# A change to a kernel

A Trainium2 kernel in Tile for eight cores. Each change is traced through the code before it is run; then its result is given, and at the end why.

## The inputs

From the reference program:

~~~python
D_MODEL = 2048
BATCH = 1
SEQ = 256
DEPTH = 2
GRID_W = 64
N_MIXERS = 2
HEAD_DIM = 128
A_HEADS = 16
A_KV_HEADS = 4
ROPE_THETA = 10000.0
A_Q_BLOCK = 128
A_QKV_WIDTH = (A_HEADS + 2 * A_KV_HEADS) * HEAD_DIM
B_GROUPS = ((128, 1), (512, 4), (2048, 16))
B_HEADS_PER_GROUP = 8
B_Q_BLOCK = 64
B_WIDTH = len(B_GROUPS) * B_HEADS_PER_GROUP * HEAD_DIM
B_QKV_WIDTH = 3 * B_WIDTH
REL_BUCKETS = 32
REL_MAX_DISTANCE = 1024
D_FF = 5632
CONV_WIDTH = 3
EPS = 1e-6
NEG_INF = -1e30
N_A_LAYERS = (DEPTH + 1) // 2
N_B_LAYERS = DEPTH // 2
kernel_name = "hybrid_axial_gqa_dilated_convffn_encoder"
_drawn_inputs = setup_float32
def setup_float32(seed: int = 0) -> dict:
    key = jax.random.key(0)
    ks = jax.random.split(key, 16)
    f32 = jnp.float32
    nrm = lambda k, shape, sc: jax.random.normal(k, shape, f32) * sc
    return {
        "x": jax.random.normal(ks[0], (BATCH, SEQ, D_MODEL), f32),
        "a_w_qkv": nrm(ks[1], (N_A_LAYERS, D_MODEL, A_QKV_WIDTH), D_MODEL ** -0.5),
        "a_w_o": nrm(ks[2], (N_A_LAYERS, A_HEADS * HEAD_DIM, D_MODEL), (A_HEADS * HEAD_DIM) ** -0.5),
        "a_q_gain": 1.0 + nrm(ks[3], (N_A_LAYERS, HEAD_DIM), 0.02),
        "a_k_gain": 1.0 + nrm(ks[4], (N_A_LAYERS, HEAD_DIM), 0.02),
        "b_w_qkv": nrm(ks[5], (N_B_LAYERS, D_MODEL, B_QKV_WIDTH), D_MODEL ** -0.5),
        "b_w_o": nrm(ks[6], (N_B_LAYERS, B_WIDTH, D_MODEL), B_WIDTH ** -0.5),
        "rel_bias": nrm(ks[7], (REL_BUCKETS, len(B_GROUPS) * B_HEADS_PER_GROUP), 0.5),
        "mix_norm": 1.0 + nrm(ks[8], (DEPTH, D_MODEL), 0.02),
        "ffn_norm": 1.0 + nrm(ks[9], (DEPTH, D_MODEL), 0.02),
        "w_up": nrm(ks[10], (DEPTH, D_MODEL, 2 * D_FF), D_MODEL ** -0.5),
        "conv_w": nrm(ks[11], (DEPTH, CONV_WIDTH, 2 * D_FF), CONV_WIDTH ** -0.5),
        "conv_b": nrm(ks[12], (DEPTH, 2 * D_FF), 0.01),
        "w_down": nrm(ks[13], (DEPTH, D_FF, D_MODEL), D_FF ** -0.5),
        "final_norm": 1.0 + nrm(ks[14], (D_MODEL,), 0.02),
    }
def setup_float32(seed=0):
    import zlib
    import numpy as np
    out = dict(_drawn_inputs(seed))
    spreads = {}
    factors = {'a_q_gain': 8.0,
     'a_k_gain': 8.0,
     'mix_norm': 8.0,
     'conv_b': 5.507,
     'final_norm': 21.625,
     'ffn_norm': 4.929,
     'rel_bias': 3.565}
    for name, (base, spread) in spreads.items():
        noise = np.random.default_rng([zlib.crc32(name.encode()), seed]).standard_normal(out[name].shape)
        drawn = base * np.exp(spread * noise) if base else spread * noise
        out[name] = __import__('jax').numpy.asarray(drawn.astype(out[name].dtype))
    for name, factor in factors.items():
        out[name] = (out[name] * factor).astype(out[name].dtype)
    return out
def setup_inputs():
    return {k: jnp.asarray(v).astype(jnp.bfloat16) for k, v in setup_float32(0).items()}
~~~

## The kernel

This version passes the check below.

~~~python
import math
import ml_dtypes
import numpy as np
import concourse.bass as bass
from concourse import mybir
BF = mybir.dt.bfloat16
F32 = mybir.dt.float32
F16 = mybir.dt.float16
I32 = mybir.dt.int32
ALU = mybir.AluOpType
ACTF = mybir.ActivationFunctionType
AX = mybir.AxisListType
G8 = [list(range(8))]
ALL = ("core_a", "core_b", "hbm")
EPS = 1e-6
SCALE = 128 ** -0.5
NEG = -1e30
FF = 704
def input_shard_spec():
    return {
        "a_w_o": (None, None, ALL),
        "b_w_o": (None, None, ALL),
        "w_down": (None, ALL, None),
        "ffn_norm": (None, ALL),
        "final_norm": (ALL,),
    }
def _bf(a):
    return np.ascontiguousarray(np.asarray(a, np.float32).astype(ml_dtypes.bfloat16))
def _bucket(rel):
    nb, max_exact = 16, 8
    base = np.where(rel > 0, nb, 0)
    n = np.abs(rel)
    nf = np.maximum(n, 1).astype(np.float32)
    large = max_exact + (
        np.log(nf / np.float32(max_exact)) / np.float32(math.log(1024 / max_exact)) * np.float32(nb - max_exact)
    ).astype(np.int32)
    large = np.minimum(large, nb - 1)
    return base + np.where(n < max_exact, n, large)
def _rope_tables():
    pos = np.arange(256)
    inv = (10000.0 ** (-np.arange(32, dtype=np.float64) / 32)).astype(np.float32)
    rows = (pos // 64).astype(np.float32)[:, None] * inv[None]
    cols = (pos % 64).astype(np.float32)[:, None] * inv[None]
    t = [np.cos(rows), np.cos(cols), np.sin(rows), np.sin(cols), -np.sin(rows), -np.sin(cols)]
    return np.stack(t, axis=1).astype(np.float32)
def kernel(tc, ins, outs):
    nc = tc.nc
    out = outs[0]
    ident_np = np.eye(128)
    c_ident = nc.inline_tensor(_bf(np.stack([ident_np, ident_np[::-1]], axis=1)), name="c_ident")
    c_rope = nc.inline_tensor(np.ascontiguousarray(_rope_tables().reshape(2, 128, 6, 32).transpose(1, 0, 2, 3)), name="c_rope")
    delta = np.arange(511) - 255
    oh = np.zeros((32, 512), np.float32)
    oh[_bucket(delta), np.arange(511)] = 1.0
    c_oh = nc.inline_tensor(_bf(oh), name="c_oh")
    mk = np.full((24, 512), NEG, np.float32)
    for g, dil in enumerate((1, 4, 16)):
        ok = (np.abs(delta) <= 64 * dil) & (delta % dil == 0)
        mk[g * 8:(g + 1) * 8, :511][:, ok] = 0.0
    c_mask = nc.inline_tensor(mk, name="c_mask")
    with tc.sbuf_pool(name="const", bufs=1) as cp, tc.sbuf_pool(name="wts", bufs=1) as wp, \
            tc.sbuf_pool(name="big", bufs=1) as bp, tc.sbuf_pool(name="work", bufs=2) as kp, \
            tc.psum_pool(name="ps", bufs=7) as pp, tc.psum_pool(name="pw", bufs=1) as pw, \
            tc.tile_pool(name="dr", bufs=1, space=bass.MemoryType.DRAM) as dp:
        def bank(shape=(128, 512), dt=F32, name="bk"):
            return pp.tile(list(shape), dt, name=name, tag="bk")
        chain = []
        def after(inst, on, why):
            tc.add_manual_dep(inst.ins, on.ins.name, mybir.DependencyInfo(mybir.DependencyClass.Sync, mybir.DependencyReason.DATA), reason=why)
        def load(out_, in_, depth=3):
            d = nc.sync.dma_start(out=out_, in_=in_)
            if len(chain) >= depth:
                after(d, chain[-depth], "pace")
            chain.append(d)
            return d
        gates = {}
        def opens(name, inst):
            for d in gates.pop(name, []):
                after(d, inst, name)
        ordered = tc.manual_schedule(engines={mybir.EngineType.PE, mybir.EngineType.DVE, mybir.EngineType.Activation, mybir.EngineType.SP})
        ordered.__enter__()
        x_sb = [bp.tile([128, 2048], BF, name=f"x_sb{t}", tag=("A", "A2")[t]) for t in range(2)]
        ident = cp.tile([128, 2, 128], BF, name="ident")
        idb = ident[:, 0, :]
        flip = ident[:, 1, :]
        grow0 = cp.tile([16, 128], BF, name="grow0")
        grow = cp.tile([8, 128], BF, name="grow")
        rope = bp.tile([128, 2, 6, 32], F32, name="rope", tag="oy0")
        gqk = cp.tile([128, 2, 128], BF, name="gqk")
        nc.sync.dma_start(out=x_sb[0][:], in_=ins["x"][0, 0:128, :])
        pid = nc.sync.partition_id()
        nc.scalar.dma_start(out=ident[:], in_=c_ident[:, :, :])
        nc.scalar.dma_start(out=grow0[:], in_=ins["mix_norm"][0, :].rearrange("(k p) -> k p", p=128))
        identf = cp.tile([128, 128], F32, name="identf")
        wqa = wp.tile([128, 16, 512], BF, name="wqa", tag="wqa")
        aq = ins["a_w_qkv"]
        kv = pid // 2
        chunks = ((0, 4), (4, 8), (8, 12), (12, 14), (14, 16))
        for c, (k0, k1) in enumerate(chunks):
            rows = slice(k0 * 128, k1 * 128)
            ks = slice(k0, k1)
            nc.sync.dma_start(out=wqa[:, ks, 0:256], in_=aq[0, rows, bass.ds(pid * 256, 256)].rearrange("(k p) c -> p k c", p=128))
            nc.sync.dma_start(out=wqa[:, ks, 256:384], in_=aq[0, rows, bass.ds(kv * 128 + 2048, 128)].rearrange("(k p) c -> p k c", p=128))
            nc.sync.dma_start(out=wqa[:, ks, 384:512], in_=aq[0, rows, bass.ds(kv * 128 + 2560, 128)].rearrange("(k p) c -> p k c", p=128))
            if c == 0:
                nc.sync.dma_start(out=x_sb[1][:], in_=ins["x"][0, 128:256, :])
            if c == 2:
                nc.sync.dma_start(out=gqk[:, 0, :], in_=ins["a_q_gain"][0, :].partition_broadcast(128))
                nc.sync.dma_start(out=gqk[:, 1, :], in_=ins["a_k_gain"][0, :].partition_broadcast(128))
                nc.sync.dma_start(out=rope[:], in_=c_rope[:, :, :, :])
        def small(out_, in_):
            nc.sync.dma_start(out=out_, in_=in_)
        xres = cp.tile([128, 2, 256], BF, name="xres")
        small(xres[:], ins["x"][0, :, bass.ds(pid * 256, 256)].rearrange("(t p) c -> p t c", p=128))
        small(grow[0:4, :], ins["ffn_norm"][:, :].rearrange("l (k p) -> (l k) p", p=128))
        small(grow[4:6, :], ins["mix_norm"][1, bass.ds(pid * 256, 256)].rearrange("(k p) -> k p", p=128))
        gfin = cp.tile([128, 256], BF, name="gfin")
        onesw = bp.tile([128, 512], BF, name="onesw", tag="warm")
        nc.vector.memset(onesw[:], 1.0)
        onesf = cp.tile([128, 128], F32, name="onesf")
        nc.vector.memset(onesf[:], 1.0)
        oneb = cp.tile([128, 1], BF, name="oneb")
        nc.vector.memset(oneb[:], 1.0)
        nhalf = cp.tile([128, 4], F32, name="nhalf")
        nc.vector.memset(nhalf[:], -0.5)
        dummy = cp.tile([128, 1], F32, name="dummy")
        def warm(n, cols=512):
            a = onesw[:, 0:128]
            wbank = pw.tile([128, 512], F32, name="wbank", tag="pw")
            for _ in range(n):
                nc.tensor.matmul(wbank[:, 0:cols], a, onesw[:, 0:cols], start=True, stop=True)
        def preload(func):
            nc.scalar.activation(dummy[:], nhalf[:, 0:1], func)
        idh = cp.tile([128, 128], F16, name="idh")
        nc.vector.tensor_copy(idh[:], idb)
        nc.gpsimd.tensor_copy(identf[:], idb)
        ssx = cp.tile([128, 2], F32, name="ssx")
        junk = bp.tile([128, 2048], BF, name="junk", tag="hx0")
        xT = [bp.tile([128, 16, 128], BF, name=f"xT{t}", tag=("B", "B2")[t]) for t in range(2)]
        wqs = wqa[:].bitcast(F16)
        gTa = cp.tile([128, 16], F32, name="gTa")
        pq = [bank(), bank()]
        def x_in(t):
            nc.scalar.activation(junk[:], x_sb[t][:], ACTF.Square, accum_out=ssx[:, t:t + 1])
            for gk in range(2):
                pt = bank([128, 8, 128], BF)
                for k in range(8):
                    kb = gk * 8 + k
                    nc.tensor.transpose(pt[:, k, :], x_sb[t][:, kb * 128:(kb + 1) * 128], idb)
                nc.vector.tensor_copy(xT[t][:, gk * 8:(gk + 1) * 8, :], pt[:])
        def qkv_mm(c, t):
            for kb in range(*chunks[c]):
                nc.tensor.matmul(pq[t][:], xT[t][:, kb, :], wqs[:, kb, :], start=kb == 0, stop=kb == 15)
        def fold(c):
            for kb in range(*chunks[c]):
                nc.vector.tensor_scalar(wqs[:, kb, :], wqa[:, kb, :], gTa[:, kb:kb + 1], None, ALU.mult)
        preload(ACTF.Exp)
        warm(8)
        x_in(0)
        pg = bank([128, 16], BF)
        nc.tensor.transpose(pg[:], grow0[:], idb[0:16, 0:16])
        nc.vector.tensor_copy(gTa[:], pg[:])
        fold(0)
        warm(5)
        qkv_mm(0, 0)
        x_in(1)
        qkv_mm(0, 1)
        tab = [bp.tile([128, 2, 3, 128], F32, name=f"tab{t}", tag=("act", "qkT")[t]) for t in range(2)]
        def tables(t):
            for hh, gi in ((0, 0), (2, 1)):
                g4 = gqk[:, gi, :].rearrange("p (a b c) -> p a b c", a=2, b=2)
                cv_ = tab[t][:, 0, hh, :].rearrange("p (a b c) -> p a b c", a=2, b=2)
                sv_ = tab[t][:, 1, hh, :].rearrange("p (a b c) -> p a b c", a=2, b=2)
                nc.gpsimd.tensor_tensor(cv_, rope[:, t, 0:2, :].unsqueeze(2).to_broadcast([128, 2, 2, 32]), g4, ALU.mult)
                nc.gpsimd.tensor_tensor(sv_, rope[:, t, 2:6, :].rearrange("p (b a) c -> p a b c", b=2), g4, ALU.mult)
            nc.scalar.copy(tab[t][:, :, 1, :], tab[t][:, :, 0, :])
        rstd = cp.tile([128, 2], F32, name="rstd")
        fold(1)
        for t in range(2):
            qkv_mm(1, t)
        epsv = cp.tile([128, 2], F32, name="epsv")
        nc.vector.tensor_scalar(rstd[:], ssx[:], 1.0 / 2048, EPS, ALU.mult, ALU.add)
        nc.vector.tensor_scalar(epsv[:], rstd[:], EPS, None, ALU.mult)
        nc.gpsimd.tensor_tensor(rstd[:], rstd[:], nhalf[:, 0:2], ALU.pow)
        fold(2)
        qkv_mm(2, 0)
        fold(3)
        qkv_mm(3, 0)
        qkv_mm(2, 1)
        fold(4)
        for t in range(2):
            tables(t)
        qkv_mm(4, 0)
        qkv_mm(3, 1)
        qkv_mm(4, 1)
        stok = cp.tile([128, 2], F32, name="stok")
        sinv = cp.tile([128, 2], F32, name="sinv")
        sbc = cp.tile([128, 256], F32, name="sbc")
        nc.vector.tensor_scalar(stok[:].bitcast(I32), rstd[:].bitcast(I32), 0x7F800000, None, ALU.bitwise_and)
        nc.vector.reciprocal(sinv[:], stok[:])
        dg0 = [kp.tile([128, 128], F32, name="dg") for _ in range(2)]
        for t in range(2):
            nc.vector.tensor_scalar(dg0[t][:], identf[:], stok[:, t:t + 1], None, ALU.mult)
        woa = [bp.tile([128, 8, 256], BF, name=f"woa{i}", tag=("A", "A2")[i]) for i in range(2)]
        crow = cp.tile([88, 128], BF, name="crow")
        cw = ins["conv_w"].rearrange("l t n -> (l t) n")
        cb = ins["conv_b"]
        aux = bp.tile([32, 2048], BF, name="aux", tag="B")
        oh_sb = aux[:, 0:512]
        ln = aux[0:24, 512:1024]
        mask_sb = aux[0:24, 1024:2048].bitcast(F32)
        rb = cp.tile([32, 24], BF, name="rb")
        smalls = []
        for gv in range(2):
            for lt in range(6):
                smalls.append((crow[gv * 30 + lt * 5:gv * 30 + lt * 5 + 5, :], cw[lt, bass.ds(pid * FF + gv * 5632, 640)].rearrange("(c p) -> c p", p=128)))
            smalls.append((crow[60:66, gv * 64:(gv + 1) * 64], cw[:, bass.ds(pid * FF + gv * 5632 + 640, 64)]))
            for l in range(2):
                smalls.append((crow[66 + gv * 10 + l * 5:71 + gv * 10 + l * 5, :], cb[l, bass.ds(pid * FF + gv * 5632, 640)].rearrange("(c p) -> c p", p=128)))
            smalls.append((crow[86:88, gv * 64:(gv + 1) * 64], cb[:, bass.ds(pid * FF + gv * 5632 + 640, 64)]))
        smalls += [(oh_sb, c_oh[:, :]), (mask_sb, c_mask[:, :]), (rb[:], ins["rel_bias"][:, :]), (gfin[:], ins["final_norm"][:].partition_broadcast(128))]
        def some_small(n):
            for _ in range(min(n, len(smalls))):
                small(*smalls.pop(0))
        def load_up(l):
            w = wp.tile([128, 16, 2 * FF], BF, name=f"wup{l}", tag="wup")
            w5 = wp.tile([128, 16, 128], BF, name=f"w5{l}", tag="w5")
            for r in range(8):
                for gv in range(2):
                    d = load(w[:, r * 2:(r + 1) * 2, gv * FF:(gv + 1) * FF],
                         ins["w_up"][l, r * 256:(r + 1) * 256, bass.ds(pid * FF + gv * 5632, FF)].rearrange("(k p) c -> p k c", p=128))
                    n = 2 * r + gv
                    if n >= (8, 8)[l]:
                        gates.setdefault(f"up{l}", []).append(d)
                    elif n >= 4:
                        gates.setdefault(("o0", "y0")[l], []).append(d)
                    some_small(2)
            return w, w5
        def load_down(l):
            w = wp.tile([128, 6, 2048], BF, name=f"wdn{l}", tag="wdn")
            for c in range(5):
                for h in range(2):
                    load(w[:, c, h * 1024:(h + 1) * 1024], ins["w_down"][l, c * 128:(c + 1) * 128, h * 1024:(h + 1) * 1024])
            load(w[0:64, 5, :], ins["w_down"][l, 640:704, :])
            return w
        for i in range(2):
            for h in range(2):
                load(woa[i][:, h * 4:h * 4 + 4], ins["a_w_o"][0, i * 1024 + h * 512:i * 1024 + h * 512 + 512].rearrange("(k p) c -> p k c", p=128))
                some_small(2)
        wup0 = load_up(0)
        some_small(99)
        qT = bp.tile([128, 3, 256], F32, name="qTa", tag="qTa")
        va = cp.tile([128, 2, 128], F16, name="va")
        cs = cp.tile([128, 2, 3], F32, name="cs")
        scq = cp.tile([128, 2, 2], F32, name="scq")
        nscq = cp.tile([128, 2, 2], F32, name="nscq")
        rq = [kp.tile([128, 3, 128], F32, name="t1", tag="wa") for _ in range(2)]
        rt = [kp.tile([128, 3, 128], F32, name="t2", tag="wb") for _ in range(2)]
        ptq = [bank([128, 2, 128], F32) for _ in range(2)]
        ptk = bank([128, 2, 128], F32)
        def head_ssq(t, heads):
            for hh in heads:
                nc.scalar.activation(junk[:, hh * 128:(hh + 1) * 128], pq[t][:, hh * 128:(hh + 1) * 128], ACTF.Square, accum_out=cs[:, t, hh:hh + 1])
        def rope_mul(t, h0, h1):
            n = h1 - h0
            qk = pq[t][:, h0 * 128:h1 * 128]
            nc.vector.tensor_tensor(rq[t][:, h0:h1], qk.rearrange("p (h d) -> p h d", h=n), tab[t][:, 0, h0:h1], ALU.mult)
            t2v = rt[t][:, h0:h1].rearrange("p h (a b c) -> p (h a) b c", a=2, b=2)
            qv = qk.rearrange("p (x b c) -> p x b c", x=2 * n, b=2)
            sgv = tab[t][:, 1, h0:h1].rearrange("p h (a b c) -> p (h a) b c", a=2, b=2)
            for b in range(2):
                nc.vector.tensor_tensor(t2v[:, :, b, :], qv[:, :, 1 - b, :], sgv[:, :, 1 - b, :], ALU.mult)
        def rope_add(t, h0, h1):
            nc.vector.tensor_tensor(rq[t][:, h0:h1], rq[t][:, h0:h1], rt[t][:, h0:h1], ALU.add)
        def head_rstd(h0, h1):
            c = cs[:, :, h0:h1]
            nc.vector.scalar_tensor_tensor(c, c, 1.0 / 128, epsv[:].unsqueeze(2).to_broadcast([128, 2, h1 - h0]), ALU.mult, ALU.add)
            nc.gpsimd.tensor_tensor(c, c, nhalf[:].rearrange("p (t h) -> p t h", t=2)[:, :, 0:h1 - h0], ALU.pow)
        def k_out(t):
            kk = kp.tile([128, 128], F32, name="kk", tag="dg")
            nc.vector.tensor_scalar(kk[:], rq[t][:, 2, :], cs[:, t, 2:3], None, ALU.mult)
            nc.tensor.transpose(ptk[:, t, :], kk[:], identf[:])
        def q_out(t):
            for hh in range(2):
                nc.tensor.transpose(ptq[t][:, hh, :], rq[t][:, hh, :], identf[:])
        def q_copy(t):
            cp_ = nc.scalar.copy if t == 0 else nc.vector.tensor_copy
            cp_(qT[:, 0:2, t * 128:(t + 1) * 128], ptq[t][:, 0:2])
        hres = cp.tile([128, 2, 256], F32, name="hres")
        gT = cp.tile([128, 8], F32, name="gT")
        prx = bank([128, 520], BF)
        prv = prx[:, 0:512].rearrange("p (j t f) -> p j t f", j=2, t=2)
        for t in range(2):
            for j in range(2):
                nc.tensor.transpose(prv[:, j, t, :], xres[:, t, j * 128:(j + 1) * 128], idb)
        nc.tensor.transpose(prx[:, 512:518], grow[0:6, :], idb[0:6, 0:6])
        pb0 = bank([128, 256], F32)
        for t in range(2):
            nc.tensor.matmul(pb0[:, t * 128:(t + 1) * 128], onesf[:], dg0[t][:], start=True, stop=True)
        def v_copy(t):
            nc.scalar.activation(va[:, t, :], pq[t][:, 384:512], ACTF.Copy, scale=rstd[:, t:t + 1])
        head_ssq(0, (2,))
        rope_mul(0, 0, 3)
        head_ssq(1, (2,))
        head_rstd(2, 3)
        rope_add(0, 0, 3)
        head_ssq(0, (0, 1))
        v_copy(0)
        warm(2)
        q_out(0)
        q_copy(0)
        rope_mul(1, 2, 3)
        rope_add(1, 2, 3)
        head_ssq(1, (0, 1))
        warm(1)
        k_out(0)
        k_out(1)
        nc.scalar.copy(qT[:, 2, :], ptk[:].rearrange("p t q -> p (t q)"))
        head_rstd(0, 2)
        nc.scalar.copy(sbc[:], pb0[:])
        nc.scalar.copy(hres[:], prx[:, 0:512].rearrange("p (j n) -> p j n", j=2))
        nc.scalar.copy(gT[:, 0:6], prx[:, 512:518])
        rope_mul(1, 0, 2)
        v_copy(1)
        rope_add(1, 0, 2)
        nc.vector.tensor_scalar(scq[:], cs[:, :, 0:2], SCALE, None, ALU.mult)
        nc.vector.tensor_scalar(nscq[:], scq[:], -1.0, None, ALU.mult)
        def allgather(dst, src, stream):
            with tc.collective(replica_groups=G8, shared_outs=[dst], sems=1, stream=stream) as cc:
                (recv,) = cc.sems
                inc = cc.remote_dma_broadcast_einops(dst, src, remote_sem=recv, repeat="R p f -> S p R f")
                cc.wait_inc(recv, inc, acquire=[dst])
        def alltoall(dst, src, stream):
            with tc.collective(replica_groups=G8, shared_outs=[dst], sems=1, stream=stream) as cc:
                (recv,) = cc.sems
                inc = cc.remote_dma_broadcast_einops(dst, src, remote_sem=recv, rearrange="R p (S f) -> S p R f")
                cc.wait_inc(recv, inc, acquire=[dst])
        psc = [None, None]
        pA = [kp.tile([128, 2, 256], F16, name="pA", tag="wa") for _ in range(2)]
        mxA = cp.tile([128, 2, 2], F32, name="mxA")
        lsA = cp.tile([128, 2, 2], F32, name="lsA")
        pTA = [kp.tile([128, 2, 2, 128], F16, name="pT", tag="wb") for _ in range(2)]
        def a_max(t, hh):
            m = mxA[:, t, hh:hh + 1]
            nc.vector.tensor_reduce(m, psc[t][hh][:], AX.X, ALU.max)
            nc.vector.tensor_tensor(m, m, nscq[:, t, hh:hh + 1], ALU.mult)
            nc.scalar.activation(pA[t][:, hh, :], psc[t][hh][:], ACTF.Exp, bias=m, scale=scq[:, t, hh:hh + 1], accum_out=lsA[:, t, hh:hh + 1])
        def a_norm(t, hh):
            nc.vector.reciprocal(lsA[:, t, hh:hh + 1], lsA[:, t, hh:hh + 1])
            nc.vector.tensor_scalar(pA[t][:, hh, :], pA[t][:, hh, :], lsA[:, t, hh:hh + 1], None, ALU.mult)
        oall = [None, None]
        def a_tail(t):
            a_tail1(t)
            a_tail2(t)
        def a_tail1(t):
            pt = [bank([128, 2, 128], F16) for _ in range(2)]
            for kb in range(2):
                for hh in range(2):
                    nc.tensor.transpose(pt[kb][:, hh, :], pA[t][:, hh, kb * 128:(kb + 1) * 128], idh[:])
            nc.vector.tensor_copy(pTA[t][:, 0], pt[0][:])
            nc.scalar.copy(pTA[t][:, 1], pt[1][:])
        def a_tail2(t):
            po = bank([128, 256], F32)
            for kb in range(2):
                nc.tensor.matmul(po[:], va[:, kb, :], pTA[t][:, kb].rearrange("p h q -> p (h q)"), start=kb == 0, stop=kb == 1)
            osend = kp.tile([128, 256], F16, name="osend", tag="wc")
            opens(f"o{t}", nc.vector.tensor_copy(osend[:], po[:]))
            orecv = bp.tile([128, 8, 256], F16, name=f"oall{t}", tag=f"oy{t}")
            allgather(orecv[:], osend[:], f"s{t}")
            oall[t] = orecv
        def a_scores(t):
            psc[t] = [bank([128, 256], F32) for _ in range(2)]
            for hh in range(2):
                nc.tensor.matmul(psc[t][hh][:], qT[:, hh, t * 128:(t + 1) * 128], qT[:, 2, :], start=True, stop=True)
        a_scores(0)
        q_out(1)
        warm(3)
        a_max(0, 0)
        a_max(0, 1)
        q_copy(1)
        a_scores(1)
        a_norm(0, 0)
        a_norm(0, 1)
        a_tail1(0)
        a_max(1, 0)
        a_tail2(0)
        a_max(1, 1)
        a_norm(1, 0)
        a_norm(1, 1)
        warm(10)
        hx = []
        def wo_a(t, between=None):
            wo_stage(lambda kb: woa[kb // 8][:, kb % 8], oall[t], 2, t, lambda r, m: 2 * r + m, 0, f"s{t + 2}", hx, "up0", between)
        def wo_mm(w, xall, nper, t, kb_of, between=None):
            pha = bank([128, 512], F32)
            ph = [pha[:, 0:128], pw.tile([128, 128], F32, name="phb", tag="pw")[:]]
            for j in range(2):
                nc.tensor.matmul(ph[j], identf[:], hres[:, j, t * 128:(t + 1) * 128], start=True, stop=False)
            for j in range(2):
                n = 0
                for r in range(8):
                    for m in range(nper):
                        nc.tensor.matmul(ph[j], w(kb_of(r, m))[:, j * 128:(j + 1) * 128], xall[:, r, m * 128:(m + 1) * 128],
                                         start=False, stop=n == 8 * nper - 1)
                        n += 1
                if j == 0 and between is not None:
                    between()
            return ph, pha[:, 256:257]
        def wo_stage(w, xall, nper, t, kb_of, gain_col, stream, hd, gate, between=None):
            ph, pss = wo_mm(w, xall, nper, t, kb_of, between)
            steps = wo_rest(ph, pss, t, gain_col, stream, hd, gate)
            next(steps)
            if t == 0:
                next(steps)
            else:
                trail.append(steps)
        trail = []
        def send_hx1():
            next(trail.pop())
        def wo_rest(ph, pss, t, gain_col, stream, hd, gate):
            msg = kp.tile([128, 258], F16, name="msg", tag="msgj0")
            sq = kp.tile([128, 2, 128], BF, name="sq", tag="sqj0")
            ts = slice(t * 128, (t + 1) * 128)
            for j in range(2):
                nc.scalar.activation(sq[:, j, :], ph[j], ACTF.Square)
                nc.vector.scalar_tensor_tensor(msg[:, j * 128:(j + 1) * 128], ph[j], gT[:, gain_col + j:gain_col + j + 1], sbc[:, ts], ALU.mult, ALU.mult)
                nc.vector.tensor_copy(hres[:, j, ts], ph[j])
            yield
            for j in range(2):
                mm = nc.tensor.matmul(pss, sq[:, j, :], oneb[:], start=j == 0, stop=j == 1)
            nc.scalar.copy(msg[:, 256:258].bitcast(F32), pss)
            recv = bp.tile([128, 8, 258], F16, name=f"hx{t}", tag=f"hx{t}")
            allgather(recv[:].bitcast(F32), msg[:].bitcast(F32), stream)
            hd.append(recv)
            yield
        def rstd_row(recv_ssq, dst_row, t):
            nc.vector.tensor_reduce(dst_row, recv_ssq, AX.X, ALU.add)
            nc.vector.tensor_scalar(dst_row, dst_row, 1.0 / 2048, EPS, ALU.mult, ALU.add)
            nc.gpsimd.tensor_tensor(dst_row, dst_row, nhalf[:, 0:1], ALU.pow)
            nc.vector.tensor_tensor(dst_row, dst_row, sinv[:, t:t + 1], ALU.mult)
        def rstd_diag(dst_row):
            dg = kp.tile([128, 128], F32, name="dg")
            nc.vector.tensor_scalar(dg[:], identf[:], dst_row, None, ALU.mult)
            return dg
        def rstd_bc(dg, dst_col):
            pb = bank([128, 128], F32)
            nc.tensor.matmul(pb[:], onesf[:], dg[:], start=True, stop=True)
            nc.scalar.copy(dst_col, pb[:])
        def ssq_view(recv, off):
            return recv[:, :, off:off + 2].bitcast(F32).rearrange("p r o -> p (r o)")
        def up_stage(l, hx, w, hooks):
            rrow = kp.tile([128, 2], F32, name="rrow")
            rbc = kp.tile([128, 256], F32, name="rbc")
            pu = [bank([128, 2, 256], F32) for _ in range(6)]
            def lhs(i, gv, kb):
                if i < 5:
                    return w[0][:, kb, gv * FF + i * 128:gv * FF + (i + 1) * 128]
                return w[1][:, kb, :]
            act = bp.tile([128, 6, 256], F16, name=f"act{l}", tag="act")
            for r in range(8):
                for gv in range(2):
                    nc.vector.tensor_copy(w[1][:, 2 * r:2 * r + 2, gv * 64:(gv + 1) * 64], w[0][:, 2 * r:2 * r + 2, gv * FF + 640:gv * FF + 704])
                if r in hooks:
                    hooks[r]()
                if r == 7:
                    rstd_row(ssq_view(hx[1], 256), rrow[:, 1:2], 1)
                    dgs.append(rstd_diag(rrow[:, 1:2]))
                for i in range(6):
                    for gv in range(2 if i < 5 else 1):
                        for j in range(2):
                            mu = nc.tensor.matmul(pu[i][:, gv, 0:128], lhs(i, gv, 2 * r + j), hx[0][:, r, j * 128:(j + 1) * 128],
                                                  start=r == 0 and j == 0 and gv == 0, stop=r == 7 and j == 1, skip_group_check=True)
                            opens(f"up{l}", mu)
                if r == 1:
                    rstd_row(ssq_view(hx[0], 256), rrow[:, 0:1], 0)
                    dgs = [rstd_diag(rrow[:, 0:1])]
            rstd_bc(dgs[0], rbc[:, 0:128])
            order = (5, 0, 1, 2, 3, 4)
            st = {}
            def wcol(i, gv, tap):
                if i < 5:
                    col = gv * 30 + l * 15 + tap * 5 + i if tap < 3 else 66 + gv * 10 + l * 5 + i
                else:
                    col = 60 + l * 3 + tap if tap < 3 else 86 + l
                return cvT[:, col:col + 1]
            def conv1(i):
                for gv in range(2 if i < 5 else 1):
                    us = kp.tile([128, 256], F32, name=f"us{gv}")
                    nc.vector.tensor_tensor(us[:], pu[i][:, gv, :], rbc[:], ALU.mult)
                    c = kp.tile([128, 256], F32, name=f"cv{gv}", bufs=3)
                    bias = wcol(i, gv, 3) if i == 5 else 0.0
                    nc.scalar.activation(c[:], us[:], ACTF.Identity, bias=bias, scale=wcol(i, gv, 1))
                    d = None
                    if i in (0, 1, 2, 3):
                        d = kp.tile([128, 256], F32, name=f"cd{gv}", tag=("wa", "wb")[gv])
                        nc.scalar.activation(d[:], us[:], ACTF.Identity, scale=wcol(i, gv, 2))
                    st[i, gv] = (us, c, d)
            def conv2(i):
                for gv in range(2 if i < 5 else 1):
                    us, c, d = st[i, gv]
                    nc.vector.scalar_tensor_tensor(c[:, 1:256], us[:, 0:255], wcol(i, gv, 0), c[:, 1:256], ALU.mult, ALU.add)
                    if d is not None:
                        nc.gpsimd.tensor_tensor(c[:, 0:255], c[:, 0:255], d[:, 1:256], ALU.add)
                    else:
                        nc.vector.scalar_tensor_tensor(c[:, 0:255], us[:, 1:256], wcol(i, gv, 2), c[:, 0:255], ALU.mult, ALU.add)
            def silu(i):
                c = st[i, 0][1]
                if i < 5:
                    nc.scalar.activation(c[:], c[:], ACTF.Silu, bias=wcol(i, 0, 3))
                else:
                    nc.scalar.activation(c[0:64, :], c[0:64, :], ACTF.Silu)
                    vl = kp.tile([128, 256], F32, name="vl", tag="wc")
                    nc.scalar.copy(vl[0:64, :], c[64:128, :])
                    st[i, 1] = vl
            def glu(i):
                c = st[i, 0][1]
                if i < 5:
                    nc.vector.scalar_tensor_tensor(act[:, i, :], st[i, 1][1][:], wcol(i, 1, 3), c[:], ALU.add, ALU.mult)
                else:
                    nc.vector.tensor_tensor(act[0:64, 5, :], c[0:64, :], st[i, 1][0:64, :], ALU.mult)
            for n, i in enumerate(order):
                for gv in range(2 if i < 5 else 1):
                    for r in range(8):
                        for j in range(2):
                            nc.tensor.matmul(pu[i][:, gv, 128:256], lhs(i, gv, 2 * r + j), hx[1][:, r, j * 128:(j + 1) * 128],
                                             start=False, stop=r == 7 and j == 1, skip_group_check=True)
                    if n == 0 and gv == 0:
                        rstd_bc(dgs[1], rbc[:, 128:256])
                if n > 1:
                    silu(order[n - 2])
                conv1(i)
                if n > 0:
                    conv2(order[n - 1])
                if n > 1:
                    glu(order[n - 2])
            silu(order[4])
            conv2(order[5])
            glu(order[4])
            silu(order[5])
            glu(order[5])
            return act
        def down_mm(j, act, w, pd, cs_):
            for c in cs_:
                for s_ in range(8):
                    np_ = 64 if c == 5 else 128
                    nc.tensor.matmul(pd[s_ // 2][:, s_ % 2, :], w[0:np_, c, s_ * 256 + j * 128:s_ * 256 + (j + 1) * 128], act[0:np_, c, :],
                                     start=c == 5 and s_ % 2 == 0, stop=c == 4, skip_group_check=True)
        def down_send(l, j, pd):
            snd = bp.tile([128, 8, 256], F16, name=f"snd{l}{j}", tag="B" if j == 0 else "B2")
            for s2 in range(4):
                if s2 % 2 == 0:
                    nc.scalar.copy(snd[:, 2 * s2:2 * s2 + 2, :], pd[s2][:])
                else:
                    last = nc.vector.tensor_copy(snd[:, 2 * s2:2 * s2 + 2, :], pd[s2][:])
            opens(f"snd{j}", last)
            rcv = bp.tile([128, 8, 256], F16, name=f"rcv{l}{j}", tag="A" if j == 0 else "A2")
            alltoall(rcv[:], snd[:].rearrange("p s f -> p (s f)"), f"s{j}")
            return rcv
        def down_reduce(j, rcv, gain_col):
            pr = bank([128, 256], F32)
            nc.tensor.matmul(pr[:], identf[:], hres[:, j, :], start=True, stop=False)
            for r in range(8):
                nc.tensor.matmul(pr[:], idh[:], rcv[:, r, :], start=False, stop=r == 7)
            msg = kp.tile([128, 260], F16, name=f"msgj{j}")
            sq = kp.tile([128, 256], BF, name=f"sqj{j}")
            def square():
                nc.scalar.activation(sq[:], pr[:], ACTF.Square)
            if j == 1:
                square()
            mm = nc.vector.scalar_tensor_tensor(msg[:, 0:256], pr[:], gT[:, gain_col + j:gain_col + j + 1], sbc[:], ALU.mult, ALU.mult)
            if j == 0:
                square()
            nc.vector.tensor_copy(hres[:, j, :], pr[:])
            return msg, sq
        def ssq_mm(sqs):
            pss = bank([128, 2], F32)
            for t in range(2):
                for j in range(2):
                    nc.tensor.matmul(pss[:, t:t + 1], sqs[j][:, t * 128:(t + 1) * 128], oneb[:], start=j == 0, stop=j == 1)
            return pss
        wo_a(0)
        a_tail1(1)
        a_tail2(1)
        preload(ACTF.Silu)
        cvT = cp.tile([128, 88], F32, name="cvT")
        lines = dp.tile([24, 512], BF, name="lines")
        def mid0():
            pc = bank([128, 88], BF)
            warm(2)
            nc.tensor.transpose(pc[:], crow[:], idb[0:88, 0:88])
            nc.vector.tensor_copy(cvT[:], pc[:])
            pl = bank([24, 512], F32)
            nc.tensor.matmul(pl[:], rb[:], oh_sb, start=True, stop=True)
            nc.vector.tensor_tensor(ln, pl[:], mask_sb, ALU.add)
        mid0()
        warm(8)
        wdn = load_down(0)
        small(lines[:], ln)
        act = up_stage(0, hx, wup0, {3: lambda: wo_a(1), 4: send_hx1})
        wqb = wp.tile([128, 16, 9, 128], BF, name="wqb", tag="wqb")
        wqv = wqb[:].rearrange("p (r j) n c -> p r j n c", j=2)
        for j in range(2):
            for j9 in ((0, 1, 3, 4, 6, 7, 2, 5, 8) if j == 0 else (1, 4, 7, 0, 3, 6, 2, 5, 8)):
                src = ins["b_w_qkv"][0, :, bass.ds(pid * 128 + j9 * 1024, 128)].rearrange("(r j p) c -> p r j c", j=2, p=128)
                for h in range(2):
                    d = load(wqv[:, h * 4:h * 4 + 4, j, j9, :], src[:, h * 4:h * 4 + 4, j, :], depth=4)
                    if j == 1 and j9 in (0, 3, 6, 2, 5, 8):
                        gates.setdefault("snd1", []).append(d)
        mflip = cp.tile([128, 3, 384], BF, name="mflip")
        for g in range(3):
            base_ap = lines[bass.ds(pid + g * 8, 1), 0:384]
            small(mflip[:, g, :], bass.AP(base_ap.tensor, base_ap.offset, [[1, 128], [1, 384]], dep_tracking_offset=0))
        wob = wp.tile([128, 24, 256], BF, name="wob", tag="wqa")
        for c in range(4):
            d = load(wob[:, c * 6:(c + 1) * 6], ins["b_w_o"][0, c * 768:(c + 1) * 768].rearrange("(k p) c -> p k c", p=128))
            gates.setdefault("qkv1", []).append(d)
        preload(ACTF.Exp)
        wup1 = load_up(1)
        pd = [bank([128, 2, 256], F32) for _ in range(4)]
        down_mm(0, act, wdn, pd, (5, 0, 1, 2, 3, 4))
        rcv0 = down_send(0, 0, pd)
        pd = [bank([128, 2, 256], F32) for _ in range(4)]
        down_mm(1, act, wdn, pd, (5, 0, 1, 2))
        msg0, sq0 = down_reduce(0, rcv0, 4)
        hj = [bp.tile([128, 8, 256], F16, name="hj0", tag="hx0"), bp.tile([128, 8, 260], F16, name="hj1", tag="hx1")]
        allgather(hj[0][:].bitcast(F32), msg0[:, 0:256].bitcast(F32), "s2")
        down_mm(1, act, wdn, pd, (3, 4))
        rcv1 = down_send(0, 1, pd)
        wdn = load_down(1)
        pqk = [bank([128, 2, 256], F32) for _ in range(3)]
        pv = [bank([128, 384], F32) for _ in range(2)]
        def qk_mm(j, g, c, c0=0, c1=256):
            for r in range(8):
                mm = nc.tensor.matmul(pqk[g][:, c, c0:c1], wqb[:, 2 * r + j, 3 * g + c, :], hj[j][:, r, c0:c1],
                                      start=j == 0 and c == 0 and c0 == 0 and r == 0, stop=j == 1 and r == 7, skip_group_check=True)
                if j == 1:
                    opens("qkv1", mm)
        def v_mm(j, t):
            for r in range(8):
                nc.tensor.matmul(pv[t][:].rearrange("p (g d) -> p g d", g=3), hj[j][:, r, t * 128:(t + 1) * 128],
                                 wqb[:, 2 * r + j, :, :].rearrange("p (g c) d -> p g c d", c=3)[:, :, 2, :],
                                 start=j == 0 and r == 0, stop=j == 1 and r == 7)
        warm(4)
        for g in range(2):
            qk_mm(0, g, 0, 0, 128)
            qk_mm(0, g, 1)
        msg1, sq1 = down_reduce(1, rcv1, 4)
        qk_mm(0, 2, 0, 0, 128)
        pss = ssq_mm((sq0, sq1))
        nc.vector.tensor_copy(msg1[:, 256:260].bitcast(F32), pss[:])
        allgather(hj[1][:].bitcast(F32), msg1[:].bitcast(F32), "s3")
        qk_mm(0, 2, 1)
        v_mm(0, 0)
        v_mm(0, 1)
        rrow = kp.tile([128, 2], F32, name="rrow")
        rbc = kp.tile([128, 256], F32, name="rbc")
        sv = hj[1][:, :, 256:260].bitcast(F32)
        dgs = []
        for t in range(2):
            rstd_row(sv[:, :, t], rrow[:, t:t + 1], t)
            dgs.append(rstd_diag(rrow[:, t:t + 1]))
        qkT = bp.tile([128, 3, 2, 256], F16, name="qkT", tag="qkT")
        vb = bp.tile([128, 2, 3, 128], F16, name="vb", tag="qTa")
        rbq = kp.tile([128, 256], F32, name="rbq", tag="cv0", bufs=3)
        def k_scale(g):
            nc.vector.tensor_tensor(qkT[:, g, 1, :], pqk[g][:, 1, :], rbc[:], ALU.mult)
        def q_scale(g, t):
            ts = slice(t * 128, (t + 1) * 128)
            nc.vector.tensor_tensor(qkT[:, g, 0, ts], pqk[g][:, 0, ts], rbq[:, ts], ALU.mult)
        for g in range(3):
            qk_mm(1, g, 1)
        for t in range(2):
            rstd_bc(dgs[t], rbc[:, t * 128:(t + 1) * 128])
        nc.vector.tensor_scalar(rbq[:], rbc[:], SCALE, None, ALU.mult)
        for g in range(3):
            qk_mm(1, g, 0, 0, 128)
            k_scale(g)
            q_scale(g, 0)
        psA = [None, None]
        psB = [None, None]
        pB = [kp.tile([128, 3, 256], F16, name="pB", tag="wa") for _ in range(2)]
        lsB = [None, None]
        def b_scores(t):
            psA[t] = bank([128, 2, 256], F32)
            psB[t] = bank([128, 256], F32)
            for g in range(3):
                dst = psA[t][:, g, :] if g < 2 else psB[t][:]
                nc.tensor.matmul(dst, qkT[:, g, 0, t * 128:(t + 1) * 128], qkT[:, g, 1, :], start=True, stop=False)
                nc.tensor.matmul(dst, flip, mflip[:, g, 128 - 128 * t:384 - 128 * t], start=False, stop=True)
        def b_max(t):
            mx3 = kp.tile([128, 2], F32, name="mx3")
            nc.vector.tensor_reduce(mx3[:, 0:1], psA[t][:], AX.XY, ALU.max)
            nc.vector.tensor_reduce(mx3[:, 1:2], psB[t][:], AX.X, ALU.max)
            mx = kp.tile([128, 1], F32, name="mxB")
            nc.vector.tensor_reduce(mx[:], mx3[:], AX.X, ALU.max)
            nc.vector.tensor_scalar(mx[:], mx[:], -1.0, None, ALU.mult)
            lsB[t] = kp.tile([128, 2], F32, name="lsB")
            nc.scalar.activation(pB[t][:, 0:2, :], psA[t][:], ACTF.Exp, bias=mx[:], accum_out=lsB[t][:, 0:1])
            nc.scalar.activation(pB[t][:, 2, :], psB[t][:], ACTF.Exp, bias=mx[:], accum_out=lsB[t][:, 1:2])
        def b_norm(t):
            l1 = kp.tile([128, 1], F32, name="l1")
            nc.vector.tensor_tensor(l1[:], lsB[t][:, 0:1], lsB[t][:, 1:2], ALU.add)
            nc.vector.reciprocal(l1[:], l1[:])
            nc.vector.tensor_scalar(pB[t][:], pB[t][:], l1[:], None, ALU.mult)
        yall = [None, None]
        pTB = [None, None]
        def b_tail1(t):
            pt = [bank([128, 2, 2, 128], F16), bank([128, 2, 128], F16)]
            pT = kp.tile([128, 3, 2, 128], F16, name="pTB", tag="wb")
            for g in range(3):
                for kb in range(2):
                    dst = pt[0][:, g, kb, :] if g < 2 else pt[1][:, kb, :]
                    nc.tensor.transpose(dst, pB[t][:, g, kb * 128:(kb + 1) * 128], idh[:])
            nc.vector.tensor_copy(pT[:, 0:2], pt[0][:])
            nc.scalar.copy(pT[:, 2], pt[1][:])
            pTB[t] = pT
        def b_tail2(t):
            pT = pTB[t]
            po = bank([128, 3, 128], F32)
            for g in range(3):
                for kb in range(2):
                    nc.tensor.matmul(po[:, g, :], vb[:, kb, g, :], pT[:, g, kb, :], start=kb == 0, stop=kb == 1)
            ysend = kp.tile([128, 384], F16, name="ysend", tag="wc")
            mm = nc.vector.tensor_copy(ysend[:], po[:].rearrange("p g q -> p (g q)"))
            opens(f"y{t}", mm)
            yall[t] = bp.tile([128, 8, 384], F16, name=f"yall{t}", tag=f"oy{t}")
            allgather(yall[t][:], ysend[:], f"s{t}")
        def v_out(t):
            nc.scalar.activation(vb[:, t].rearrange("p g d -> p (g d)"), pv[t][:], ACTF.Copy, scale=rrow[:, t:t + 1])
        warm(2)
        b_scores(0)
        b_max(0)
        for t in range(2):
            v_mm(1, t)
            v_out(t)
        b_norm(0)
        b_tail1(0)
        for g in range(2):
            qk_mm(0, g, 0, 128, 256)
        b_tail2(0)
        qk_mm(0, 2, 0, 128, 256)
        for g in range(3):
            qk_mm(1, g, 0, 128, 256)
            q_scale(g, 1)
        hx = []
        def wo_b(t, between=None):
            wo_stage(lambda kb: wob[:, kb], yall[t], 3, t, lambda r, m: m * 8 + r, 2, f"s{t + 2}", hx, "up1", between)
        b_scores(1)
        b_max(1)
        b_norm(1)
        wo_b(0)
        b_tail1(1)
        b_tail2(1)
        preload(ACTF.Silu)
        warm(5)
        stf = cp.tile([128, 2], F32, name="stf")
        eps2 = cp.tile([128, 2], F32, name="eps2")
        nc.vector.tensor_scalar(stf[:], stok[:], 2048 ** -0.5, None, ALU.mult)
        nc.vector.tensor_tensor(eps2[:], stok[:], stok[:], ALU.mult)
        nc.vector.tensor_scalar(eps2[:], eps2[:], EPS / 8, None, ALU.mult)
        act = up_stage(1, hx, wup1, {3: lambda: wo_b(1), 4: send_hx1})
        def fdown_mm(t, pd, cs_):
            for c in cs_:
                for q in range(4):
                    np_ = 64 if c == 5 else 128
                    nc.tensor.matmul(pd[q][:], act[0:np_, c, t * 128:(t + 1) * 128], wdn[0:np_, c, q * 512:(q + 1) * 512], start=c == 5, stop=c == 4)
        def fsend(t, pd):
            snd = bp.tile([128, 8, 256], F16, name=f"fsnd{t}", tag=("B", "B2")[t])
            for q in range(4):
                src = pd[q][:].rearrange("p (s f) -> p s f", s=2)
                if q % 2 == 0:
                    nc.scalar.copy(snd[:, 2 * q:2 * q + 2, :], src)
                else:
                    nc.vector.tensor_copy(snd[:, 2 * q:2 * q + 2, :], src)
            rcv = bp.tile([128, 8, 256], F16, name=f"frcv{t}", tag=("A", "A2")[t])
            alltoall(rcv[:], snd[:].rearrange("p s f -> p (s f)"), f"s{t}")
            return rcv
        def fresid(t):
            pr = [bank([128, 128], F32) for _ in range(2)]
            for j in range(2):
                nc.tensor.matmul(pr[j][:], hres[:, j, t * 128:(t + 1) * 128], identf[:], start=True, stop=False)
            return pr
        def freduce(t, pr, rcv):
            fin = kp.tile([128, 262], F16, name="fin", tag="wc")
            nc.vector.tensor_copy(fin[:, 260:262].bitcast(F32), eps2[:, t:t + 1])
            ssq = fin[:, 256:260].bitcast(F32)
            for j in range(2):
                for r in range(8):
                    nc.tensor.matmul(pr[j][:], idh[:], rcv[:, r, j * 128:(j + 1) * 128], start=False, stop=r == 7)
            def scale(j):
                nc.vector.scalar_tensor_tensor(fin[:, j * 128:(j + 1) * 128], pr[j][:], stok[:, t:t + 1], gfin[:, j * 128:(j + 1) * 128], ALU.mult, ALU.mult)
            def square(j):
                nc.scalar.activation(junk2[:], pr[j][:], ACTF.Square, scale=stf[:, t:t + 1], accum_out=ssq[:, j:j + 1])
            scale(0)
            square(1)
            square(0)
            scale(1)
            frecv = bp.tile([128, 8, 262], F16, name=f"frecv{t}", tag=f"hx{t}")
            allgather(frecv[:].bitcast(F32), fin[:].bitcast(F32), f"s{t + 2}")
            return frecv
        def fout(t, frecv):
            fr = kp.tile([128, 1], F32, name="fr")
            nc.vector.tensor_reduce(fr[:], frecv[:, :, 256:262].bitcast(F32), AX.XY, ALU.add)
            nc.gpsimd.tensor_tensor(fr[:], fr[:], nhalf[:, 0:1], ALU.pow)
            osb = bp.tile([128, 2048], BF, name=f"osb{t}", tag=("oy0", "oy1")[t])
            for n, (a, b) in enumerate(((0, 2), (2, 5), (5, 8))):
                cols = slice(a * 256, b * 256)
                nc.vector.tensor_scalar(osb[:, cols].rearrange("p (r f) -> p r f", r=b - a), frecv[:, a:b, 0:256], fr[:], None, ALU.mult)
                q = nc.scalar if n == 1 else nc.sync
                q.dma_start(out=out[0, t * 128:(t + 1) * 128, cols], in_=osb[:, cols])
        junk2 = kp.tile([128, 128], BF, name="junk2", tag="dg")
        pd = [bank([128, 512], F32) for _ in range(4)]
        fdown_mm(0, pd, (5, 0, 1, 2, 3, 4))
        rcv0 = fsend(0, pd)
        pd = [bank([128, 512], F32) for _ in range(4)]
        fdown_mm(1, pd, (5,))
        pr0 = fresid(0)
        fdown_mm(1, pd, (0, 1))
        fr0 = freduce(0, pr0, rcv0)
        fdown_mm(1, pd, (2, 3, 4))
        rcv1 = fsend(1, pd)
        pr1 = fresid(1)
        warm(8)
        fout(0, fr0)
        fr1 = freduce(1, pr1, rcv1)
        fout(1, fr1)
        ordered.__exit__(None, None, None)
~~~

## The check

Each version is built for the chip and then run in the instruction-level simulator with its race detector on. The run must end, and the outputs must be finite and agree with the reference within bounds. A version can fail by a data race, a semaphore race, a deadlock, NaN or inf, wrong values, a read of memory that it has not written, or a refusal by the build. The simulator fills memory that was never written with NaN and refuses most reads of bytes that still belong to an earlier tile. Tile gives a tile its slot at its first write; tiles of one tag take their slots in the order in which the code first writes them, while other ready work may be reordered; a deadlock over slots is found when the kernel is built.

## Change 1, to the kernel above

~~~diff
--- before.py
+++ after.py
@@ -184,9 +184,9 @@
         nc.gpsimd.tensor_tensor(rstd[:], rstd[:], nhalf[:, 0:2], ALU.pow)
         fold(2)
         qkv_mm(2, 0)
+        qkv_mm(2, 1)
         fold(3)
         qkv_mm(3, 0)
-        qkv_mm(2, 1)
         fold(4)
         for t in range(2):
             tables(t)
@@ -202,7 +202,8 @@
         for t in range(2):
             nc.vector.tensor_scalar(dg0[t][:], identf[:], stok[:, t:t + 1], None, ALU.mult)
         woa = [bp.tile([128, 8, 256], BF, name=f"woa{i}", tag=("A", "A2")[i]) for i in range(2)]
-        crow = cp.tile([88, 128], BF, name="crow")
+        crow = cp.tile([16, 768], BF, name="crow")
+        nc.gpsimd.memset(crow[:], 0.0)
         cw = ins["conv_w"].rearrange("l t n -> (l t) n")
         cb = ins["conv_b"]
         aux = bp.tile([32, 2048], BF, name="aux", tag="B")
@@ -212,12 +213,11 @@
         rb = cp.tile([32, 24], BF, name="rb")
         smalls = []
         for gv in range(2):
-            for lt in range(6):
-                smalls.append((crow[gv * 30 + lt * 5:gv * 30 + lt * 5 + 5, :], cw[lt, bass.ds(pid * FF + gv * 5632, 640)].rearrange("(c p) -> c p", p=128)))
-            smalls.append((crow[60:66, gv * 64:(gv + 1) * 64], cw[:, bass.ds(pid * FF + gv * 5632 + 640, 64)]))
-            for l in range(2):
-                smalls.append((crow[66 + gv * 10 + l * 5:71 + gv * 10 + l * 5, :], cb[l, bass.ds(pid * FF + gv * 5632, 640)].rearrange("(c p) -> c p", p=128)))
-            smalls.append((crow[86:88, gv * 64:(gv + 1) * 64], cb[:, bass.ds(pid * FF + gv * 5632 + 640, 64)]))
+            n = (704, 640)[gv]
+            smalls.append((crow[gv * 6:gv * 6 + 6, 0:n], cw[:, bass.ds(pid * FF + gv * 5632, n)]))
+            smalls.append((crow[12 + gv * 2:14 + gv * 2, 0:n], cb[:, bass.ds(pid * FF + gv * 5632, n)]))
+        smalls.append((crow[6:12, 704:768], cw[:, bass.ds(pid * FF + 5632 + 640, 64)]))
+        smalls.append((crow[14:16, 704:768], cb[:, bass.ds(pid * FF + 5632 + 640, 64)]))
         smalls += [(oh_sb, c_oh[:, :]), (mask_sb, c_mask[:, :]), (rb[:], ins["rel_bias"][:, :]), (gfin[:], ins["final_norm"][:].partition_broadcast(128))]
         def some_small(n):
             for _ in range(min(n, len(smalls))):
@@ -230,9 +230,9 @@
                     d = load(w[:, r * 2:(r + 1) * 2, gv * FF:(gv + 1) * FF],
                          ins["w_up"][l, r * 256:(r + 1) * 256, bass.ds(pid * FF + gv * 5632, FF)].rearrange("(k p) c -> p k c", p=128))
                     n = 2 * r + gv
-                    if n >= (8, 8)[l]:
+                    if n >= 8:
                         gates.setdefault(f"up{l}", []).append(d)
-                    elif n >= 4:
+                    elif n >= (6, 4)[l]:
                         gates.setdefault(("o0", "y0")[l], []).append(d)
                     some_small(2)
             return w, w5
@@ -478,11 +478,8 @@
             order = (5, 0, 1, 2, 3, 4)
             st = {}
             def wcol(i, gv, tap):
-                if i < 5:
-                    col = gv * 30 + l * 15 + tap * 5 + i if tap < 3 else 66 + gv * 10 + l * 5 + i
-                else:
-                    col = 60 + l * 3 + tap if tap < 3 else 86 + l
-                return cvT[:, col:col + 1]
+                row = gv * 6 + l * 3 + tap if tap < 3 else 12 + gv * 2 + l
+                return cvT[:, i, row:row + 1]
             def conv1(i):
                 for gv in range(2 if i < 5 else 1):
                     us = kp.tile([128, 256], F32, name=f"us{gv}")
@@ -582,13 +579,17 @@
         a_tail1(1)
         a_tail2(1)
         preload(ACTF.Silu)
-        cvT = cp.tile([128, 88], F32, name="cvT")
+        cvT = cp.tile([128, 6, 16], F32, name="cvT")
         lines = dp.tile([24, 512], BF, name="lines")
         def mid0():
-            pc = bank([128, 88], BF)
+            pc = bank([128, 6, 16], BF)
             warm(2)
-            nc.tensor.transpose(pc[:], crow[:], idb[0:88, 0:88])
-            nc.vector.tensor_copy(cvT[:], pc[:])
+            for i in range(6):
+                nc.tensor.transpose(pc[:, i, :], crow[:, i * 128:(i + 1) * 128], idb[0:16, 0:16])
+            nc.vector.tensor_copy(cvT[:, 0:5], pc[:, 0:5])
+            nc.vector.tensor_copy(cvT[0:64, 5], pc[0:64, 5])
+            nc.vector.tensor_copy(cvT[64:128, 5, 0:6], pc[64:128, 5, 6:12])
+            nc.vector.tensor_copy(cvT[64:128, 5, 12:14], pc[64:128, 5, 14:16])
             pl = bank([24, 512], F32)
             nc.tensor.matmul(pl[:], rb[:], oh_sb, start=True, stop=True)
             nc.vector.tensor_tensor(ln, pl[:], mask_sb, ALU.add)
~~~

### Trace

1. The diff, hunk by hunk.
 - `qkv_mm(2, 1)` moves ahead of `fold(3)`: PE order, bank `pq[1]`, tile `xT[1]`.
 - `crow` becomes [16, 768] BF in pool `const` and gains `nc.gpsimd.memset(crow[:], 0.0)`.
 - The 20 conv DMAs in `smalls` become 6, so the list falls from 24 to 10.
 - Gate `o0` on `wup0` now holds n = 6, 7 instead of 4 to 7; `y0` and `up{l}` are unchanged.
 - `wcol` indexes `cvT[:, i, row]`.
 - `cvT` becomes [128, 6, 16] F32; `mid0` makes six transposes into `pc` [128, 6, 16] BF and four DVE copies.

2. The moved matmuls. Chunk 2 covers kb 8 to 11. They read `wqs[:, 8:12]`, written by `fold(2)` above them, and `xT[1]`, written in `x_in(1)`. For t = 1 the PE order is kb 0–3, 4–7, 8–11, 12–13, 14–15; `start` is still only at kb 0 and `stop` at kb 15. `pq[0]` and `pq[1]` come from two separate `bank()` calls, so neither start clears the other's bits. This hunk keeps its values.

3. Contents of `crow`. `cw` is 6 rows of 11264, row l*3 + tap.
 - gv 0: rows 0–5 take columns 0–703 from `pid * FF`.
 - gv 1: rows 6–11 take columns 0–639 from `pid * FF + 5632`, and columns 704–767 take the tail at offset 640.
 - Biases: rows 12–13 (gv 0, 704 wide) and rows 14–15 (gv 1, 640 wide plus the tail).
 - The unfilled parts are columns 704–767 of rows 0–5 and 12–13, and 640–703 of rows 6–11 and 14–15. Does the transpose read NaN there? The memset covers all 16 × 768 elements. The DMAs overwrite bytes of the same tile, so Tile orders them after it.

4. The transposes. For i = 0, in [16, 128] against `idb[0:16, 0:16]` gives [128, 16] BF, the same shape as `pg` from `grow0`. Block i starts 32·i bytes into the bank and holds 16 elements, an even, aligned run. The Trainium skill's PSUM page says a 2-byte transpose writes pairs as 4-byte words and never accumulates; every pair here is an aligned word. `pc` uses 192 bytes of one bank. Clearing the bank's bits harms no group, because only these transposes use `pc`.

5. The copies. `cvT[0:64, 5]` takes 16 values per partition. Output partitions 64–127 of block 5 are columns 704–767, where the gv 1 tail sits in rows 6–11 and 14–15; the copies put those in 0:6 and 12:14. Start partitions 0 and 64 match between source and destination.
 `wcol(5, 0, tap)` at l = 0 reads 0, 1, 2 and 12; at l = 1 it reads 3, 4, 5 and 13. All are written on 128 partitions. The unwritten cells, `cvT[64:128, 5, 6:12]` and 14:16, would need gv = 1 at i = 5, but `range(2 if i < 5 else 1)` excludes it, and `silu(5)` and `glu(5)` call no `wcol`. For i = 4, gv 1, l 1, tap 2 the row is 11, which holds the right tap. Values agree with the old layout.

6. SP order and cycles. After the four `woa` loads, eight smalls have gone: six for `crow`, then `oh_sb` and `mask_sb`. The last two wait for slot `B`, held by `xT[0]` until `qkv_mm(4, 0)`. Could SP stall on something that needs SP? Those matmuls need only `wqa`, `x_sb` and `grow0`, all issued before. The tables need `gqk` and `rope`, issued at c == 2. `rb` and `gfin` now go at n = 0, ahead of every gate. No cycle appears.
 Gate `o0` opens at the `osend` copy of `a_tail2(0)`, whose inputs need no gated load. n = 4 and 5 lose only a pacing edge.

7. Space. `crow` grows from 256 to 1536 bytes per partition and `cvT` from 352 to 384: +1312. The rest is near full, so the sum follows, each tile rounded to 32 bytes per partition.
 - `const`: `ident` 512, `grow0` 256, `grow` 256, `gqk` 512, `identf` 512, `xres` 1024, `gfin` 512, `onesf` 512, `idh` 256, `gTa` 64, `sbc` 1024, `crow` 1536, `rb` 64, `va` 512, `hres` 2048, `cvT` 384, `mflip` 2304, and sixteen of 32 (`oneb`, `nhalf`, `dummy`, `ssx`, `rstd`, `epsv`, `stok`, `sinv`, `cs`, `scq`, `nscq`, `gT`, `mxA`, `lsA`, `stf`, `eps2`) 512. Total 12800.
 - `wts`: `wqa` 16384, `wup` 45056, `w5` 4096, `wdn` 24576, `wqb` 36864. Total 126976.
 - `big`: A, A2, B, B2 at 4096 each = 16384; `oy0`, `oy1` at 6144 (`yall`) = 12288; `warm` 1024; `hx0`, `hx1` at 4192 (`frecv`) = 8384; `act`, `qkT`, `qTa` at 3072 = 9216. Total 47296.
 - `work`: `dg` 1024, `wa` 3072, `wb` 3072, `wc` 2048, `msgj0/1` 544 × 4 = 2176, `sqj0/1` 2048, `rrow` 64, `rbc` 2048, `us0/1` 4096, `cv0/1` at three bufs 6144, `mx3`, `mxB`, `lsB`, `l1`, `fr` 320. Total 26112.
 Sum: 213184 bytes.

8. Against the limit. The Trainium skill's SBUF page gives 224 KiB less 16 KiB of DMA scratch, about 208 KiB = 212992 bytes. The new sum is 192 bytes over. The old one, 213184 − 1312 = 211872, has 1120 bytes left, consistent with the passing kernel. Does rounding decide it? Unrounded, small tiles shed about 740 bytes and the total is near 212450, which fits. Tile pads SBUF tiles to 32 bytes on each partition, so the rounded sum applies. The limit is stated only as approximate, which leaves doubt; any further reserved bytes make the excess larger.

9. Weighing. The logic of the reshaped conv table, the moved matmuls and the gate change holds. The one fault is capacity: all four SBUF pools are open together and their rounded sum passes 208 KiB by 192 bytes. It would be met at build, before anything runs. The forecast is a refusal for lack of space, with a pass the alternative if the accounting is a little looser.

Verdict before the run: the build refuses it (chance of passing: 36 in 100).

### Result

The version was refused by the build.

~~~text
ValueError: Not enough space for pool "work" with 25.5 kb per partition, max_allocated=0 in MemoryType.SB. There was 25.15625 kb per partition left
Pool allocated at kernel.py:77
~~~

## Why change 1 failed

Another version passed the same check. Against the failing version:

~~~diff
--- before.py
+++ after.py
@@ -202,7 +202,7 @@
         for t in range(2):
             nc.vector.tensor_scalar(dg0[t][:], identf[:], stok[:, t:t + 1], None, ALU.mult)
         woa = [bp.tile([128, 8, 256], BF, name=f"woa{i}", tag=("A", "A2")[i]) for i in range(2)]
-        crow = cp.tile([16, 768], BF, name="crow")
+        crow = bp.tile([16, 768], BF, name="crow", tag="hx1")
         nc.gpsimd.memset(crow[:], 0.0)
         cw = ins["conv_w"].rearrange("l t n -> (l t) n")
         cb = ins["conv_b"]
~~~

`crow = cp.tile([16, 768], BF, name="crow")` takes 1536 bytes on every partition where the [88, 128] tile took 256, and `cvT` grows from 352 to 384. That adds 1312 bytes. A tile reserves its row bytes on all partitions, so swapping partitions for columns costs space although the data is much the same.

Tiles rounded to 32 bytes give `const` 12800, `wts` 126976 and `big` 47296, together 187072. `work` needs 26112, which is the 25.5 kb of the message. The message leaves 25.15625 kb, or 25760 bytes: 352 short. The rule is that all four SBUF pools must fit at once; the message enforces it. The pools and the remainder make 212832 bytes, 160 below 208 KiB; the printed code does not say what takes those 160, and the skill page gives 208 KiB only as approximate. In the passing kernel, by the same sums, 960 bytes were spare.

The repair moves `crow` to `bp` under `tag="hx1"`, whose slot is 4192 bytes for `frecv1` already. `const` shrinks by 1536 and `big` does not grow, leaving 1184 spare. This cures it: `mid0` reads `crow` before the allgather that `send_hx1` issues first writes the next tile of `hx1`.

On a chip. The build refuses this version, so no program exists and nothing reaches a chip.

The trace in hindsight. The forecast was right. Steps 7 and 8 decided it, and the sum of 26112 for `work` matches the message's 25.5 kb.

Step 8, "192 bytes over": the message gives 26112 − 25760 = 352. Step 8, "has 1120 bytes left": 25760 + 1312 − 26112 = 960. Both took 208 KiB exactly; the total available is 160 bytes less. Step 6, "need only `wqa`, `x_sb` and `grow0`": the matmuls also depend on `ident`, loaded by `nc.scalar.dma_start`; the conclusion about SP stands.

The result settles both doubts: the 32-byte rounding counts, and the usable space lies slightly under 208 KiB. Unrounded, about 212450 bytes would have fitted in 212832.

To carry over. When a change reshapes an SBUF tile from many partitions to few with longer rows, add up the bytes per partition of all open pools, rounded to 32, and treat a remainder of about a kilobyte as at risk. A short-lived tile can share the tag of a larger tile that is first written after its last read.
